# A change to a kernel

A Trainium2 kernel in raw Bass. Each change is traced through the code before it is run; then its result is given, and at the end why.

## The inputs

From the reference program:

~~~python
D_MODEL = 1024
BATCH = 1
SEQ = 256
DEPTH = 2
DEC_BATCH = 8
DEC_SEQ = 8
PAST_LEN = 256
PAGE_SIZE = 128
N_MIXERS = 2
N_ATTN_LAYERS = (DEPTH + 1) // 2
N_RET_LAYERS = DEPTH // 2
ATTN_HEADS = 16
ATTN_HEAD_DIM = 64
ATTN_WIDTH = ATTN_HEADS * ATTN_HEAD_DIM
IDX_HEADS = 8
IDX_DIM = 64
IDX_TOPK_MAX = 256
Q_BLOCK = 128
ROPE_THETA = 10000.0
ATTN_IN = 3 * ATTN_WIDTH + IDX_HEADS * IDX_DIM + IDX_DIM + IDX_HEADS
RET_HEADS = 4
RET_QK_DIM = D_MODEL // RET_HEADS
RET_V_DIM = 2 * D_MODEL // RET_HEADS
RET_CHUNK = 128
RET_IN = 2 * RET_HEADS * RET_QK_DIM + 2 * RET_HEADS * RET_V_DIM
N_EXPERTS = 16
N_GROUPS = 4
EXPERTS_PER_GROUP = N_EXPERTS // N_GROUPS
TOPK_EXPERTS = 2
EXPERT_DIM = D_MODEL // 2
DEEPNORM_ALPHA = (2 * DEPTH) ** 0.25
DEEPNORM_BETA = (8 * DEPTH) ** -0.25
LN_EPS = 1e-5
kernel_name = "hybrid_dsa_retention_moe_step"
F32 = jnp.float32
_drawn_inputs = setup_inputs
def setup_inputs(seed: int = 0) -> dict:
    key = jax.random.key(seed)
    ks = jax.random.split(key, 24)
    n_pages = PAST_LEN // PAGE_SIZE
    used = DEC_BATCH * n_pages
    pool = used + used // 4
    def nrm(k, shape, scale):
        return jax.random.normal(k, shape, F32) * scale
    return {
        'x_prompt': nrm(ks[0], (BATCH, SEQ, D_MODEL), 1.0),
        'x_sample': nrm(ks[1], (DEC_BATCH, DEC_SEQ, D_MODEL), 1.0),
        'cache_k': nrm(ks[2], (N_ATTN_LAYERS, pool, PAGE_SIZE, ATTN_HEADS, ATTN_HEAD_DIM), 1.0),
        'cache_v': nrm(ks[3], (N_ATTN_LAYERS, pool, PAGE_SIZE, ATTN_HEADS, ATTN_HEAD_DIM), 1.0),
        'cache_idx_k': nrm(ks[4], (N_ATTN_LAYERS, pool, PAGE_SIZE, IDX_DIM), 1.0),
        'state_ret': nrm(ks[5], (N_RET_LAYERS, DEC_BATCH, RET_HEADS, RET_QK_DIM, RET_V_DIM), 0.3),
        'page_table': jax.random.permutation(ks[6], pool)[:used].reshape(DEC_BATCH, n_pages).astype(jnp.int32),
        'w_in_attn': nrm(ks[7], (N_ATTN_LAYERS, D_MODEL, ATTN_IN), D_MODEL ** -0.5),
        'w_out_attn': nrm(ks[8], (N_ATTN_LAYERS, ATTN_WIDTH, D_MODEL), ATTN_WIDTH ** -0.5 * DEEPNORM_BETA),
        'w_in_ret': nrm(ks[9], (N_RET_LAYERS, D_MODEL, RET_IN), D_MODEL ** -0.5),
        'ret_norm_gain': 1.0 + nrm(ks[10], (N_RET_LAYERS, RET_HEADS * RET_V_DIM), 0.02),
        'w_out_ret': nrm(ks[11], (N_RET_LAYERS, RET_HEADS * RET_V_DIM, D_MODEL), (RET_HEADS * RET_V_DIM) ** -0.5 * DEEPNORM_BETA),
        'w_router': nrm(ks[12], (D_MODEL, N_EXPERTS), D_MODEL ** -0.5),
        'b_router': nrm(ks[13], (N_EXPERTS,), 0.01),
        'w_exp_gate': nrm(ks[14], (DEPTH, N_EXPERTS, D_MODEL, EXPERT_DIM), D_MODEL ** -0.5),
        'w_exp_up': nrm(ks[15], (DEPTH, N_EXPERTS, D_MODEL, EXPERT_DIM), D_MODEL ** -0.5),
        'w_exp_down': nrm(ks[16], (DEPTH, N_EXPERTS, EXPERT_DIM, D_MODEL), EXPERT_DIM ** -0.5 * DEEPNORM_BETA),
        'ln_gain': 1.0 + nrm(ks[17], (DEPTH, 2, D_MODEL), 0.02),
        'ln_bias': nrm(ks[18], (DEPTH, 2, D_MODEL), 0.02),
    }
def setup_inputs(seed=0):
    import zlib
    import numpy as np
    out = dict(_drawn_inputs(seed))
    spreads = {}
    factors = {'ret_norm_gain': 5.353}
    for name, (base, spread) in spreads.items():
        noise = np.random.default_rng([zlib.crc32(name.encode()), seed]).standard_normal(out[name].shape)
        drawn = base * np.exp(spread * noise) if base else spread * noise
        out[name] = __import__('jax').numpy.asarray(drawn.astype(out[name].dtype))
    for name, factor in factors.items():
        out[name] = (out[name] * factor).astype(out[name].dtype)
    return out
~~~

## The kernel

This version passes the check below. Parts that the changes do not touch are left out, as marked.

~~~python
from contextlib import ExitStack
import numpy as np
import concourse.bass as bass
from concourse import mybir
ALU = mybir.AluOpType
ACT = mybir.ActivationFunctionType
AX = mybir.AxisListType.X
F32 = mybir.dt.float32
F32R = mybir.dt.float32r
I32 = mybir.dt.int32
D = 1024
KC = D // 128
# ... lines 13 to 15 left out
ROWS = [128, 128, 64]
# ... lines 17 to 22 left out
NE, NGRP, EPG, ED = 16, 4, 4, 512
SLOTS = 64
# ... lines 25 to 36 left out
def plan_slots():
    place, before, high, high_before, held = {}, {}, {}, {}, {}
    def load(key, s):
        place[key], before[key], held[s] = s, held.get(s), key
# ... lines 41 to 87 left out
def last_product(unit):
    kind, u = unit
    if kind in ("moe0", "moe1"):
        p, what = u // 6, u % 6 // 2
        return (("gate", "up", "down")[what], int(kind[3]), p) + ((1,) if what == 2 else ())
    return {"in": ("in", IN_ORDER.index(u) if kind == "in" else 0, 2), "cache": ("pv_s", u), "out": ("proj", 0, 2, u),
            "rin": ("rin", u, 2), "rout": ("proj", 1, 2, u // 2)}[kind]
def psum_uses():
    count, use = [0] * 8, {}
    def take(key, bank):
        use[key] = (bank, count[bank])
        count[bank] += 1
    def turn(name):
        for t in range(3):
            for h in range(2):
                take((name, t, h), 2 * t + h)
    def moe(L):
# ... lines 105 to 119 stand in the diff
                    take(("scatter", L, p - 1, j), (6, 7, 5)[j % 3])
            take(("gturn", L, p), 4)
            take(("down", L, p, 0), 6)
            take(("down", L, p, 1), 7)
        for j in range(6):
            take(("scatter", L, NE // 2 - 1, j), (6, 7, 5)[j % 3])
# ... lines 126 to 132 left out
    turn("x0")
# ... lines 134 to 206 left out
USE = psum_uses()
# ... lines 208 to 260 left out
def nth(key, p):
    if isinstance(p, int):
        return USE[key(p)]
# ... lines 264 to 269 stand in the diff
        out[n] = view[:, at:at + w]
        at += w
    return out
class Chain:
    def __init__(self, eng, sem):
        self.eng, self.sem, self.n = eng, sem, 0
    def __call__(self, ins):
        self.n = self.n + 1
        ins.then_inc(self.sem, 1)
        self.eng.wait_ge(self.sem, self.n)
def build(nc, A, O):
    with ExitStack() as ctx:
        def sb(name, width, dt=F32, rows=128):
            return ctx.enter_context(nc.sbuf_tensor(name, [rows, width], dt))
        def sem(name):
            return ctx.enter_context(nc.semaphore(name))
        as_parts = {}
        def sb_with_parts(name, width):
            at = -(-nc.sbuf_base // 32) * 32
            a = sb(name, width)
            assert nc.sbuf_base == at + 4 * width
            as_parts[name] = nc.alloc_sbuf_tensor_at(name + "_parts", [128, width], F32R, offset=at)
            return a
# ... lines 293 to 299 stand in the diff
        stats = sb("stats", 3 * 12 + 3 * 2 + 3 * 4)
        epst = sb("epst", 1)
        pages = sb("pages", NSEQ * 2, I32, 1)
        most = sb("most", 4, I32, 1)
        wrt = sb("wrt", KC * NE)
        bro = sb("bro", NE)
        ARENA = 22030
        narrow = nc.alloc_sbuf_tensor_at("narrow_parts", [128, KC * W_KW], F32R, offset=-(-nc.sbuf_base // 32) * 32)
        arena = sb_with_parts("arena", ARENA)
        bank = [ctx.enter_context(nc.psum_tensor(f"bank{b}", [128, 512], F32)) for b in range(8)]
        X = Xt[:, :].rearrange("p (t d) -> p t d", t=3)
        XT = XTt[:, :].rearrange("p (c t) -> p c t", c=KC)
# ... lines 312 to 320 left out
        def part(width, start=None):
            if start is not None:
                at[0] = start
            a = arena[:, at[0]:at[0] + width]
            at[0] += width
            assert at[0] <= ARENA, at[0]
            return a
# ... lines 328 to 357 left out
        PT = part(1024).rearrange("p (b n) -> p b n", b=2)
        osel = part(256)
        O2 = part(64)
# ... lines 361 to 367 stand in the diff
        rt = [ys[:, i * 3 * NE:(i + 1) * 3 * NE] for i in range(8)]
        gatev = part(3 * NE).rearrange("p (t e) -> p t e", t=3)
        place = part(3 * NE).rearrange("p (t e) -> p t e", t=3)
        chosen = part(3 * NE).rearrange("p (t e) -> p t e", t=3)
# ... lines 372 to 379 stand in the diff
        v = part(3 * RH * RV).rearrange("p (t h n) -> p t h n", t=3, h=RH)
        kt_flat = part(3 * D)
        kt = kt_flat.rearrange("p (t h d) -> p t h d", t=3, h=RH)
# ... lines 383 to 390 left out
        kd = part(D).rearrange("p (h d) -> p h d", h=RH)
# ... lines 392 to 400 left out
        bank_full = [sem(f"bank_full{b}") for b in range(8)]
        bank_free = [sem(f"bank_free{b}") for b in range(8)]
        landed = [sem(f"landed{i}") for i in range(NRING)]
        state_stored = [sem(f"state_stored{s}") for s in range(NSEQ)]
        dve_step, act_step = sem("dve_step"), sem("act_step")
        x_in, com_in, attn_c_in, ret_c_in = sem("x_in"), sem("com_in"), sem("attn_c_in"), sem("ret_c_in")
        router_in, gain_in, pages_in = sem("router_in"), sem("gain_in"), sem("pages_in")
        ln_in = [sem(f"ln_in{j}") for j in range(4)]
        ik_in = sem("ik_in")
        bro_in = sem("bro_in")
        zeroed = sem("zeroed")
        e_used, re_used = sem("e_used"), sem("re_used")
        r_ready, rk_ready = sem("r_ready"), sem("rk_ready")
        tile_stored = [sem(f"tile_stored{t}") for t in range(3)]
        v_stored, y_stored = sem("v_stored"), sem("y_stored")
        relu_used, qib_ready, bias_ready = sem("relu_used"), sem("qib_ready"), sem("bias_ready")
        qb_ready, new_kt = sem("qb_ready"), sem("new_kt")
        max_s, exp_s, p_s, o2_s = sem("max_s"), sem("exp_s"), sem("p_s"), sem("o2_s")
        max_ready, exp_ready, p_ready = sem("max_ready"), sem("exp_ready"), sem("p_ready")
        var_ready, std_ready, x_ready, y_begun = sem("var_ready"), sem("std_ready"), sem("x_ready"), sem("y_begun")
# ... lines 421 to 426 stand in the diff
        qm_ready, kd_ready, go_ready = sem("qm_ready"), sem("kd_ready"), sem("go_ready")
        high_ready, low_ready, first_low_ready, x_high = (sem("high_ready"), sem("low_ready"), sem("first_low_ready"),
                                                          sem("x_high"))
        ro_high, ro_ready, rout_used = sem("ro_high"), sem("ro_ready"), sem("rout_used")
        extra_landed = [sem("extra_landed0"), sem("extra_landed1")]
        ys_high, oht_ready = sem("ys_high"), sem("oht_ready")
        half_ready, silu_ready = sem("half_ready"), sem("silu_ready")
        NIN = len(IN_ORDER)
        block = ctx.enter_context(nc.Block())
        NPAIR = NE // 2
        def wait_full(eng, *key):
            b, n = USE[key]
            eng.wait_ge(bank_full[b], n + 1)
            return bank[b]
        def wait_emptied(eng, *key):
            b, n = USE[key]
            eng.wait_ge(bank_free[b], n + 1)
# ... lines 444 to 485 left out
        def high_part(act, d):
# ... lines 487 to 489 left out
            for k in ([slice(0, 4), slice(4, 8)] if d == 0 else [slice(0, 8)]):
                act.activation(rounded(key)[:, k], weights(key)[:, k], ACT.Copy).then_inc(high_ready, 1)
        def low_part(pool, d):
            key = PARTED[d]
            pool.wait_ge(high_ready, d + 2)
            pool.tensor_tensor(single(weights(key)), weights(key), rounded(key), ALU.subtract).then_inc(low_ready, 1)
# ... lines 496 to 506 left out
        def expert_load(sp, L, j, p, parity=0):
# ... lines 508 to 514 left out
            if isinstance(p, int):
                src = expert_weights(L, what, 2 * p + j % 2)
                sp.wait_ge(bank_full[b], USE[last_product((f"moe{L}", 6 * (p - back) + j))][1] + 1)
            else:
                sp.wait_ge(bank_full[b], k - back * dn + 1)
# ... lines 520 to 538 left out
        def overflow_loads(sp, L):
            S = over[L]
            def body(n, b, e):
                for name, buf in (("gate", 0), ("up", 1), ("down", 0)):
                    src = A["w_exp_" + name][L, bass.ds(e, 1)].rearrange("o (k p) n -> p (o k) n", p=128)
                    sp.wait_ge(S["pe"], n * OV["pe"] + (3 if name == "down" else 1))
                    sp.dma_start(wover[buf].rearrange("p (k n) -> p k n", k=4 if name == "down" else KC), src).then_inc(S[name], 16)
            wait_full(sp, "gate", L, NPAIR - 1)
# ... lines 547 to 549 left out
        def _(sp):
            sp.dma_start(pages[0:1, :], A["page_table"].rearrange("s g -> (s g)").rearrange("(o s) -> o s", o=1)).then_inc(pages_in, 16)
            for t in range(3):
                sp.dma_start(X[0:ROWS[t], t, :], token_rows(A["x_p"], A["x_s"], t)).then_inc(x_in, 16)
            for kind, u in STREAM:
# ... lines 555 to 566 left out
                if kind == "cache":
                    if u == 0:
                        sp.wait_ge(pages_in, 16)
                    for g in range(2):
                        page = sp.value_load(pages[0:1, 2 * u + g:2 * u + g + 1], min_val=0, max_val=A["cache_k"].shape[1] - 1)
                        for j, cache in enumerate((A["cache_k"], A["cache_v"])):
                            src = cache[0, bass.ds(page, 1)].rearrange("o p h d -> p (o h d)")
                            sp.dma_start(slot(where)[:, (2 * j + g) * D:(2 * j + g + 1) * D], src).then_inc(landed[where], 16)
                    continue
                sp.dma_start(weights((kind, u)), unit_source(kind, u)).then_inc(landed[where], 16)
            overflow_loads(sp, 1)
        @block.gpsimd
        def _(pool):
# ... lines 580 to 585 stand in the diff
            pool.memset(epst[:, :], EPS).then_inc(zeroed, 1)
            pool.dma_start(bro[:, :], A["b_router"].rearrange("(o e) -> o e", o=1).to_broadcast([128, NE])).then_inc(bro_in, 16)
            for L in range(2):
                pool.memset(most[0:1, 2 + L:3 + L], 0).then_inc(over[L]["pe"], 1)
            pool.wait_ge(pages_in, 16)
            for s in range(NSEQ):
                for g in range(2):
                    page = pool.value_load(pages[0:1, 2 * s + g:2 * s + g + 1], min_val=0, max_val=A["cache_k"].shape[1] - 1)
                    src = A["cache_idx_k"][0, bass.ds(page, 1)].rearrange("o p d -> p (o d)")
# ... lines 595 to 598 left out
            for t in range(3):
                pool.wait_ge(r_ready, 3 + t + 1)
                pool.dma_start(token_rows(O["ik_p"], O["ik_s"], t), R[0:ROWS[t], t, 0:ID]).then_inc(tile_stored[t], 16)
            for d in (3, 4, 5):
                low_part(pool, d)
            for n in (4, 5):
# ... lines 605 to 607 left out
                for t in range(3):
                    pool.wait_ge(r_ready, 3 * n + t + 1)
                    pool.dma_start(token_rows(O["k_p"], O["k_s"], t)[:, (n - 4) * 512:(n - 3) * 512],
                                   R[0:ROWS[t], t, :]).then_inc(tile_stored[t], 16)
            for t in range(3):
                wait_emptied(pool, "in", 7, t)
                pool.dma_start(token_rows(O["v_p"], O["v_s"], t), V[0:ROWS[t], t, :]).then_inc(v_stored, 16)
            pool.wait_ge(relu_used, IH)
            wait_full(pool, "ikturn", NSEQ - 1)
            ln_load(0)
# ... lines 618 to 623 stand in the diff
            pool.dma_start(gain, A["ret_norm_gain"][0].rearrange("(c p) -> p c", p=128), allow_slow_non_contiguous=True).then_inc(gain_in, 16)
            for n in range(1, 8):
                low_part(pool, NIN + n)
            for s in range(NSEQ):
# ... lines 628 to 636 left out
            pool.wait_ge(kd_ready, NSEQ + 1)
            ln_load(2)
            for n in range(9, 16):
# ... lines 640 to 645 stand in the diff
            for t in range(3):
                pool.wait_ge(tile_stored[t], 3 * 16)
            for b in range(2):
# ... lines 649 to 652 left out
        def wait_expert_landed(eng, L, j, p, parity, half):
            if j >= 2:
                eng.wait_ge(landed[j], p * 16 + LANDED[f"moe{L}", j])
            elif parity:
                eng.wait_ge(extra_landed[j], half * 16 + (NPAIR // 2 * L + 1) * 16)
            else:
                eng.wait_ge(landed[j], half * 16 + LANDED[f"moe{L}", j])
# ... lines 660 to 662 left out
        def experts_pe(pe, L, fill, full):
            def nfill(key, p):
                b, n = nth(key, p)
                pe.wait_ge(bank_free[b], n)
                return bank[b]
            def nemptied(key, p):
                b, n = nth(key, p)
                pe.wait_ge(bank_free[b], n + 1)
# ... lines 671 to 673 left out
            ps = fill(("counts", L))
            pe.matmul(ps[:, 0:3 * NE], C["tri"], chosen.rearrange("p t e -> p (t e)"), start=True, stop=False)
            pe.matmul(ps[:, NE:3 * NE], ones[:, :], chosen[:, 0:2, :].rearrange("p t e -> p (t e)"), start=False, stop=False)
            pe.matmul(ps[:, 2 * NE:3 * NE], ones[:, :], chosen[:, 0, :], start=False, stop=True).then_inc(full(("counts", L)), 1)
            ps = fill(("totals", L))
# ... lines 679 to 696 stand in the diff
                    pe.wait_ge(bank_free[b], n)
                    t, h = j // 2, j % 2
                    r = ROWS[t]
# ... lines 700 to 708 stand in the diff
                        wait_expert_landed(pe, L, 2 * what + j, p, parity, half)
# ... lines 710 to 729 stand in the diff
                    r = ROWS[t]
                    last = pe.transpose(ps[:, t * 128:t * 128 + r], G[0:r, t].rearrange("p j s -> p (j s)"), ident[0:r, 0:r])
                last.then_inc(full(("gturn", L, 0)), 1)
                if not first:
                    scatter(p, lambda x: x - 1, range(3, 6))
                nemptied(lambda x: ("hturn", L, x), p)
                for j in range(2):
                    wait_expert_landed(pe, L, 4 + j, p, parity, half)
                for h in range(2):
                    ps = nfill(lambda x, h=h: ("down", L, x, h), p)
                    for k in range(4):
                        for j in range(2):
# ... lines 742 to 753 stand in the diff
            scatter(NPAIR, lambda x: x - 1)
            def over_body(n, b, e):
                S = over[L]
                def wait_step(eng, k):
                    pe.wait_ge(S[eng], n * OV[eng] + k)
                wait_step("dve", 2)
# ... lines 760 to 767 stand in the diff
                    wait_step(("gate", "up")[what], 16)
                    for k in range(KC):
                        last = pe.matmul(bank[2 + what][0:64, :], xs[:, k, 0:64], wover[what].rearrange("p (k n) -> p k n", k=KC)[:, k, :],
# ... lines 771 to 773 left out
                for m in range(4):
                    last = pe.transpose(bank[4][:, m * 128:(m + 1) * 128], hid[:, m * 128:(m + 1) * 128], ident)
                last.then_inc(S["pe"], 1)
                for t in range(3):
                    r = ROWS[t]
                    last = pe.transpose(bank[5][0:64, t * 128:t * 128 + r], G[0:r, t, 0, :], ident[0:r, 0:r])
                last.then_inc(S["pe"], 1)
                wait_step("act", 3)
                wait_step("down", 16)
# ... lines 783 to 796 left out
            with pe.If(any_over):
                for b in range(8):
                    last_use = max(n for key, (bb, n) in USE.items() if bb == b and before_overflow(key, L))
                    pe.wait_ge(bank_free[b], last_use + 1)
                overflow_loop(pe, over_body)
                pe.wait_ge(over[L]["dve"], (TOK // SLOTS - 1) * NE * OV["dve"])
        @block.tensor
        def _(pe):
            def fill(key):
                b, n = USE[key]
                if n:
                    pe.wait_ge(bank_free[b], n)
                return bank[b]
            def full(key):
                return bank_full[USE[key][0]]
# ... lines 812 to 887 left out
            for n in range(8):
# ... lines 889 to 891 left out
                for t in range(3):
                    halfway = None
                    if n == 0:
                        wait_emptied(pe, "x0", t, 1)
                        wait_emptied(pe, "x0", t, 0)
# ... lines 897 to 899 left out
                    project(fill(("in", n, t)), t, x_parts, parts(key), width_of(key), halfway=halfway).then_inc(full(("in", n, t)), 1)
# ... lines 901 to 1015 left out
            for u in range(2):
                wait_landed(pe, ("out", u))
                for t in range(3):
# ... lines 1019 to 1022 left out
                    project(fill(("proj", 0, t, u)), t, lambda t, _, k: oT[:, k, t * 128:t * 128 + ROWS[t]], [weights(("out", u))]).then_inc(full(("proj", 0, t, u)), 1)
# ... lines 1024 to 1026 left out
            for n in range(8):
                pe.wait_ge(low_ready, NIN + n)
                for t in range(3):
# ... lines 1030 to 1032 left out
                    project(fill(("rin", n, t)), t, x_parts, parts(("rin", n))).then_inc(full(("rin", n, t)), 1)
# ... lines 1034 to 1102 left out
            for n in range(4):
                pe.wait_ge(low_ready, NIN + 8 + n)
                for t in range(3):
                    project(fill(("rin", 8 + n, t)), t, x_parts, parts(("rin", 8 + n))).then_inc(full(("rin", 8 + n, t)), 1)
                    if n:
                        turn_o(n - 1, t)
            for u in range(2):
                banks = [fill(("proj", 1, t, u)) for t in range(3)]
                for kh in range(2):
# ... lines 1112 to 1119 left out
                    for t in range(3):
# ... lines 1121 to 1123 left out
                        elif t == 2:
                            last.then_inc(rout_used, 1)
            turn("x3", 6, route(1))
            experts_pe(pe, 1, fill, full)
        def norm_act(act, j):
            for t in range(3):
                act.wait_ge(var_ready, 3 * j + t + 1)
                r = ROWS[t]
                act.activation(sv[0:r, t, 0:1], mv[0:r, t, 1:2], ACT.Sqrt, bias=epst[0:r, 0:1]).then_inc(std_ready, 1)
        def experts_act(act, L):
            def nth_full(key, p):
                b, n = nth(key, p)
                act.wait_ge(bank_full[b], n + 1)
                return bank[b], bank_free[b]
            act.wait_ge(logit_max, L + 1)
# ... lines 1139 to 1156 stand in the diff
                if not (isinstance(p, int) and p == 0 and L == 0):
                    act.wait_ge(oht_ready, p + NPAIR * L)
                act.activation(GT[:, :], ps[:, 0:TOK], ACT.Copy, accum_out=gs).then_inc(free, 1)
                b, n = nth(lambda x: ("gturn", L, x), p)
                act.wait_ge(bank_free[b], n + 1)
# ... lines 1162 to 1172 stand in the diff
                         (2, lambda: act.activation(sil[0:64, :], bank[2][0:64, :], ACT.Silu)),
                         (4, lambda: act.activation(hT[:, :, 0:64], bank[4][:, :].rearrange("p (m s) -> p m s", m=4)[:, :, 0:64], ACT.Copy)),
                         (5, lambda: act.activation(GT[0:64, :], bank[5][0:64, 0:TOK], ACT.Copy)),
                         (6, lambda: act.activation(ys[0:64, 0:512], bank[6][0:64, :], ACT.Copy)),
                         (7, lambda: act.activation(ys[0:64, 512:1024], bank[7][0:64, :], ACT.Copy))]
# ... lines 1178 to 1183 left out
        def _(act):
            step = Chain(act, act_step)
            def copy(out, in_):
                return act.activation(out, in_, ACT.Copy)
# ... lines 1188 to 1219 left out
            act.dma_start(arena[:, 2 * D:2 * D + sum(ATTN_C.values())], A["c_attn"]).then_inc(attn_c_in, 16)
# ... lines 1221 to 1349 left out
            def round_gated(n, t):
                wait_emptied(act, "oturn", n, t)
                cols, high = gated_places(n, t)
                copy(single(high), rlow[n][:, :, cols]).then_inc(ro_high, 1)
# ... lines 1354 to 1371 left out
        def bass_step(a, start, count, stride, width):
            part, _ = a.ap[0], a.ap[1]
            return bass.AP(a.tensor, a.offset + start, [list(part), [stride, count], [1, width]])
        def experts_dve(dve, L, step):
            def nth_full(key, p):
                b, n = nth(key, p)
                dve.wait_ge(bank_full[b], n + 1)
                return bank[b], bank_free[b]
# ... lines 1380 to 1398 left out
            dve.tensor_copy(e3[0:64, 2, :], ps[0:64, 2 * NE:3 * NE]).then_inc(freed(("router", L)), 1)
            wait_emptied(dve, "router", L)
            step(dve.tensor_reduce(one[0], e3, AX, ALU.max))
            dve.tensor_tensor(e3, e3, over16(one[0]), ALU.subtract).then_inc(logit_max, 1)
# ... lines 1403 to 1433 left out
            step(dve.tensor_scalar(chosen, sel3, TAKEN, None, ALU.is_equal))
            step(dve.tensor_tensor(gatev, e3, chosen, ALU.mult))
            dve.tensor_tensor(chosen, chosen, over16(C["valid"]), ALU.mult).then_inc(chosen_ready, 1)
            step(dve.tensor_reduce(one[1], gatev, AX, ALU.add))
            step(dve.reciprocal(one[2], one[1]))
            step(dve.tensor_tensor(gatev, gatev, over16(one[2]), ALU.mult))
            ps = wait_full(dve, "counts", L)
            dve.wait_ge(chosen_ready, L + 1)
            dve.scalar_tensor_tensor(out=place, in0=ps[:, 0:3 * NE].rearrange("p (t e) -> p t e", t=3), scalar=1.0, in1=chosen,
                                     op0=ALU.add, op1=ALU.mult).then_inc(freed(("counts", L)), 1)
# ... lines 1444 to 1463 stand in the diff
                    t, h = j // 2, j % 2
# ... lines 1465 to 1488 stand in the diff
                for h in range(2):
                    ps, free = nth_full(lambda x, h=h: ("down", L, x, h), p)
                    dve.wait_ge(ys_high, p * 2 + (2 * NPAIR * L + h + 1))
                    half = slice(h * 512, (h + 1) * 512)
# ... lines 1493 to 1510 stand in the diff
            S = over[L]
# ... lines 1512 to 1523 stand in the diff
                dve.tensor_tensor(hid[0:64, :], sil[0:64, :], bank[3][0:64, :], ALU.mult).then_inc(S["dve"], 1)
                for j in range(6):
                    dve.wait_ge(S["pe"], n * OV["pe"] + 9 + j)
                    t, h = j // 2, j % 2
                    y = Y[0:ROWS[t], t, h * 512:(h + 1) * 512]
                    dve.tensor_tensor(y, y, bank[OVER_BANK[j]][0:ROWS[t], :], ALU.add).then_inc(S["dve"], 1)
            with dve.If(overflow_any(dve, L)):
                overflow_loop(dve, over_body)
                dve.wait_ge(S["dve"], (TOK // SLOTS - 1) * NE * OV["dve"])
        @block.vector
        def _(dve):
            step = Chain(dve, dve_step)
            def rope(x, y, a, table, nh, d, r, used, ready):
                cos = table[0:r, 0, :].unsqueeze(1).to_broadcast([r, 2 * nh, d // 2])
# ... lines 1538 to 1587 left out
            def low_x(name, count):
                for t in range(3):
                    for h in range(2):
# ... lines 1591 to 1595 left out
                        dve.tensor_tensor(single(low), ps[:, :].rearrange("p (c t) -> p c t", c=4)[:, :, 0:r], single(high),
                                          ALU.subtract).then_inc(freed((name, t, h)), 1)
            low_x("x0", 0)
            for i, k in enumerate((slice(0, 4), slice(4, 8))):
                dve.wait_ge(high_ready, i + 1)
                w = weights(PARTED[0])[:, k]
                dve.tensor_tensor(single(w), w, rounded(PARTED[0])[:, k], ALU.subtract).then_inc(first_low_ready, 1)
# ... lines 1603 to 1606 left out
            dve.tensor_tensor(WP[0:64], AC["wsel"][0:64].rearrange("p (s t) -> p s t", s=NSEQ),
                              ps[0:64, 0:64].unsqueeze(1).to_broadcast([64, NSEQ, 64]), ALU.mult).then_inc(freed(("wspread",)), 1)
# ... lines 1609 to 1662 left out
            def scale(n):
# ... lines 1664 to 1668 left out
                dve.tensor_tensor(view, view, small[:, c + 6:c + 8].unsqueeze(2).to_broadcast([128, 2, nk]), ALU.mult).then_inc(p_ready, 1)
            for n in range(16):
# ... lines 1671 to 1677 left out
                dve.tensor_tensor(view, ps[:, 0:2 * nk].rearrange("p (j k) -> p j k", j=2),
                                  bias_p[:, qt, 0:nk].unsqueeze(1).to_broadcast([128, 2, nk]), ALU.add).then_inc(freed(("attn", qt, cc, par)), 1)
# ... lines 1680 to 1694 left out
            for s in range(NSEQ + 2):
# ... lines 1696 to 1723 left out
                if 0 < s <= NSEQ:
                    b = s - 1
                    ps = wait_full(dve, "pv_s", b)
                    dve.tensor_tensor(osel.rearrange("p (h d) -> p h d", h=4), ps[:, 0:256].rearrange("p (h d) -> p h d", h=4),
                                      AC["hsel"].unsqueeze(2).to_broadcast([128, 4, HD]), ALU.mult).then_inc(freed(("pv_s", b)), 1)
# ... lines 1729 to 1802 left out
            dve.tensor_tensor(kp, kp, RC["kdecay"].unsqueeze(2).to_broadcast([128, 2 * RH, RQ]), ALU.mult).then_inc(kd_ready, 1)
# ... lines 1804 to 1858 left out
            def gained(n, t):
# ... lines 1860 to 1865 left out
                dve.tensor_tensor(rlow[n][:, :, cols], ps[:, :].rearrange("p (c t) -> p c t", c=4)[:, :, 0:r],
                                  gain[:, 4 * n:4 * n + 4].unsqueeze(2).to_broadcast([128, 4, r]), ALU.mult).then_inc(freed(("oturn", n, t)), 1)
            def gated_low(n, t):
                dve.wait_ge(ro_high, 3 * n + t + 1)
                cols, high = gated_places(n, t)
                dve.tensor_tensor(single(rlow[n][:, :, cols]), rlow[n][:, :, cols], single(high),
                                  ALU.subtract).then_inc(ro_ready, 1)
# ... lines 1873 to 1914 left out
~~~

## The check

Each version is built for the chip and then run in the instruction-level simulator with its race detector on. The run must end, and the outputs must be finite and agree with the reference within bounds. A version can fail by a data race, a semaphore race, a deadlock, NaN or inf, wrong values, a read of memory that it has not written, or a refusal by the build. The simulator fills memory that was never written with NaN and refuses most reads of bytes that still belong to an earlier tile.

## Change 1, to the kernel above

~~~diff
--- before.py
+++ after.py
@@ -105,15 +105,15 @@
         take(("router", L), 6)
         take(("counts", L), 7)
         take(("totals", L), 4)
-        def gather(p):
-            take(("gather", L, p, 0), 0)
-            take(("gather", L, p, 1), 1)
+        def gather(g):
+            for q in range(4):
+                take(("gather", L, g, q), q % 2)
         gather(0)
         for p in range(NE // 2):
             take(("gate", L, p), 2)
             take(("up", L, p), 3)
-            if p < NE // 2 - 1:
-                gather(p + 1)
+            if p % 2 and p < NE // 2 - 1:
+                gather((p + 1) // 2)
             take(("hturn", L, p), 4)
             if p:
                 for j in range(6):
@@ -264,6 +264,12 @@
     (b, n1), (_, n2) = USE[key(1)], USE[key(2)]
     assert all(USE[key(i)] == (b, n1 + (i - 1) * (n2 - n1)) for i in range(1, NE // 2 - 1))
     return b, p * (n2 - n1) + (2 * n1 - n2)
+def nth_group(key, g):
+    if isinstance(g, int):
+        return USE[key(g)]
+    (b, n1), (_, n2) = USE[key(1)], USE[key(2)]
+    assert all(USE[key(i)] == (b, n1 + (i - 1) * (n2 - n1)) for i in range(1, NE // 4))
+    return b, g * (n2 - n1) + (2 * n1 - n2)
 def columns(view, names):
     out, at = {}, 0
     for n, w in names.items():
@@ -293,7 +299,7 @@
         def single(a):
             return bass.AP(as_parts[a.tensor.name][:, :].tensor, a.offset, [list(d) for d in a.ap])
         ring = sb_with_parts("ring", NRING * SLOT)
-        Xt = sb("Xt", 3 * D)
+        Xt = sb_with_parts("Xt", 3 * D)
         XTt = sb_with_parts("XTt", KC * TOK)
         com = sb("com", sum(COMMON.values()))
         ones = sb("ones", 128)
@@ -361,7 +367,7 @@
         rept = part(256).rearrange("p (b n) -> p b n", b=2)
         oT = XT
         Y = part(3 * D, 2 * D).rearrange("p (t d) -> p t d", t=3)
-        OH = part(3 * 128).rearrange("p (t j s) -> p t j s", t=3, j=2)
+        OH = part(3 * 256).rearrange("p (t j s) -> p t j s", t=3, j=4)
         G = part(3 * 128).rearrange("p (t j s) -> p t j s", t=3, j=2)
         GT = part(TOK)
         ys = part(D)
@@ -372,8 +378,10 @@
         yslow, OHT, gs = part(D), part(TOK), part(8)[:, 0:1]
         extra = [part(SLOT), part(SLOT)]
         wover = extra
-        xs = XTt[:, 0:KC * 128].rearrange("p (c s) -> p c s", c=KC)
-        sil, hid, hT = [XTt[:, KC * 128 + i * 512:KC * 128 + (i + 1) * 512] for i in range(3)]
+        XH = part(3 * D).rearrange("p (t d) -> p t d", t=3)
+        xs = XTt[:, 0:KC * 256].rearrange("p (c s) -> p c s", c=KC)
+        sil = XTt[:, KC * 256:KC * 256 + 512]
+        hid, hT = part(512), part(512)
         hT = hT.rearrange("p (m s) -> p m s", m=4)
         RC = columns(part(sum(RET_C.values()), 0), RET_C)
         at[0] = max(at[0], 2 * D)
@@ -421,6 +429,7 @@
         logit_max, logit_exp, chosen_ready, most_ready = (sem("logit_max"), sem("logit_exp"), sem("chosen_ready"),
                                                           sem("most_ready"))
         oh_ready, g_ready = sem("oh_ready"), sem("g_ready")
+        x_rounded, x_rest = sem("x_rounded"), sem("x_rest")
         over = [{e: sem(f"over_{e}{L}") for e in ("gate", "up", "down", "pe", "act", "dve")} for L in range(2)]
         sto_stored = [sem("sto_stored0"), sem("sto_stored1")]
         rvar, rstd, rnmr, o_ready = sem("rvar"), sem("rstd"), sem("rnmr"), sem("o_ready")
@@ -580,6 +589,14 @@
             def ln_load(j):
                 for dst, src in ((lng, A["ln_gain"]), (lnb, A["ln_bias"])):
                     pool.dma_start(dst, src[j // 2, j % 2:j % 2 + 1, :].to_broadcast([128, D])).then_inc(ln_in[j], 16)
+            def rest_of_x(L):
+                for t in range(3):
+                    r = ROWS[t]
+                    for h in range(2):
+                        wait_full(pool, f"x{2 * L + 1}", t, h)
+                    pool.wait_ge(x_rounded, 3 * L + t + 1)
+                    pool.wait_ge(y_begun, 3 * L + t + 1)
+                    pool.tensor_tensor(single(X[0:r, t, :]), X[0:r, t, :], single(XH[0:r, t, :]), ALU.subtract).then_inc(x_rest, 1)
             pool.memset(ones[:, :], 1.0).then_inc(zeroed, 1)
             pool.memset(qib, 0.0).then_inc(zeroed, 1)
             pool.memset(QB, 0.0).then_inc(zeroed, 1)
@@ -618,6 +635,7 @@
             pool.wait_ge(v_stored, 3 * 16)
             pool.wait_ge(x_ready, 3)
             ln_load(1)
+            rest_of_x(0)
             low_part(pool, NIN)
             pool.wait_ge(x_ready, 6)
             pool.dma_start(arena[:, 0:sum(RET_C.values())], A["c_ret"]).then_inc(ret_c_in, 16)
@@ -640,6 +658,7 @@
                 low_part(pool, NIN + n)
             pool.wait_ge(x_ready, 9)
             ln_load(3)
+            rest_of_x(1)
             for t in range(3):
                 pool.wait_ge(x_ready, 9 + t + 1)
                 pool.dma_start(token_rows(O["y_p"], O["y_s"], t), X[0:ROWS[t], t, :]).then_inc(y_stored, 16)
@@ -679,18 +698,19 @@
             for u in range(3):
                 last = pe.matmul(ps[:, 0:NE], ones[:, :], chosen[:, u, :], start=(u == 0), stop=(u == 2))
             last.then_inc(full(("totals", L)), 1)
-            def gather(p, q):
-                key = (lambda i: lambda x: ("gather", L, x + (0 if q is None else 1), i))
-                x = p if q is None else q
-                pe.wait_ge(oh_ready, p + (NPAIR * L + 1))
-                for h in range(2):
-                    ps = nfill(key(h), x) if q is not None else fill(("gather", L, 0, h))
-                    for c in range(4):
+            def gather(g):
+                pe.wait_ge(oh_ready, g + (NPAIR // 2 * L + 1))
+                for q in range(4):
+                    b, n = nth_group(lambda x, q=q: ("gather", L, x, q), g)
+                    pe.wait_ge(bank_free[b], n)
+                    for c in range(2):
                         for t in range(3):
-                            r, d = ROWS[t], slice((4 * h + c) * 128, (4 * h + c + 1) * 128)
-                            last = pe.matmul(ps[:, c * 128:(c + 1) * 128], X[0:r, t, d], OH[0:r, t].rearrange("p j s -> p (j s)"),
-                                             start=(t == 0), stop=(t == 2))
-                    last.then_inc(full(("gather", L, 0, h)), 1)
+                            r, d = ROWS[t], slice((2 * q + c) * 128, (2 * q + c + 1) * 128)
+                            to = single(OH[0:r, t].rearrange("p j s -> p (j s)"))
+                            for i, x in enumerate((XH, X)):
+                                last = pe.matmul(bank[b][:, c * 256:(c + 1) * 256], single(x[0:r, t, d]), to,
+                                                 start=(t == i == 0), stop=(t == 2 and i == 1))
+                    last.then_inc(bank_full[b], 1)
             def scatter(q, key_p, tiles=range(6)):
                 for j in tiles:
                     b, n = nth(lambda x, j=j: ("scatter", L, key_p(x), j), q)
@@ -700,9 +720,15 @@
                     to, half = single(OHT[:, t * 128:t * 128 + r]), slice(h * 512, (h + 1) * 512)
                     pe.matmul(bank[b][0:r, :], to, single(ys[:, half]), start=True, stop=False)
                     pe.matmul(bank[b][0:r, :], to, single(yslow[:, half]), start=False, stop=True).then_inc(bank_full[b], 1)
-            def pair(p, parity, half, first=False, final=False):
-                for h in range(2):
-                    nemptied(lambda x, h=h: ("gather", L, x, h), p)
+            def scatter_after_down(p):
+                nemptied(lambda x: ("down", L, x - 1, 0), p)
+                nemptied(lambda x: ("down", L, x - 1, 1), p)
+                scatter(p, lambda x: x - 1, range(3))
+            def pair(p, parity, half, group, first=False, final=False):
+                if not parity:
+                    for q in range(4):
+                        b, n = nth_group(lambda x, q=q: ("gather", L, x, q), group)
+                        pe.wait_ge(bank_free[b], n + 1)
                 for what in range(2):
                     ps = nfill(lambda x: (("gate", "up")[what], L, x), p)
                     for j in range(2):
@@ -710,20 +736,21 @@
                     for k in range(KC):
                         for j in range(2):
                             w = extra[j].rearrange("p (k n) -> p k n", k=KC) if parity and what == 0 else expert_slot(2 * what + j)
-                            last = pe.matmul(ps[64 * j:64 * j + 64, :], xs[:, k, 64 * j:64 * j + 64], w[:, k, :],
+                            x0 = 128 * parity + 64 * j
+                            last = pe.matmul(ps[64 * j:64 * j + 64, :], xs[:, k, x0:x0 + 64], w[:, k, :],
                                              start=(k == 0), stop=(k == KC - 1))
                     last.then_inc(full((("gate", "up")[what], L, 0)), 1)
-                if not final:
-                    gather(p + 1, p)
+                if parity and not final:
+                    gather(group + 1)
+                elif not first and not final:
+                    scatter_after_down(p)
                 nemptied(lambda x: ("up", L, x), p)
                 ps = nfill(lambda x: ("hturn", L, x), p)
                 for m in range(4):
                     last = pe.transpose(ps[:, m * 128:(m + 1) * 128], hid[:, m * 128:(m + 1) * 128], ident)
                 last.then_inc(full(("hturn", L, 0)), 1)
-                if not first:
-                    nemptied(lambda x: ("down", L, x - 1, 0), p)
-                    nemptied(lambda x: ("down", L, x - 1, 1), p)
-                    scatter(p, lambda x: x - 1, range(3))
+                if parity or final:
+                    scatter_after_down(p)
                 pe.wait_ge(g_ready, p + (NPAIR * L + 1))
                 ps = nfill(lambda x: ("gturn", L, x), p)
                 for t in range(3):
@@ -742,12 +769,13 @@
                             last = pe.matmul(ps[64 * j:64 * j + 64, :], hT[:, k, 64 * j:64 * j + 64],
                                              expert_slot(4 + j)[:, k, h * 512:(h + 1) * 512], start=(k == 0), stop=(k == 3))
                     last.then_inc(full(("down", L, 0, h)), 1)
-            gather(0, None)
-            pair(0, 0, 0, first=True)
+            pe.wait_ge(x_rest, 3 * (L + 1))
+            gather(0)
+            pair(0, 0, 0, 0, first=True)
             with pe.Fori(0, NPAIR // 2 - 1) as i:
-                pair(i * 2 + 1, 1, i)
-                pair(i * 2 + 2, 0, i + 1)
-            pair(NPAIR - 1, 1, NPAIR // 2 - 1, final=True)
+                pair(i * 2 + 1, 1, i, i)
+                pair(i * 2 + 2, 0, i + 1, i + 1)
+            pair(NPAIR - 1, 1, NPAIR // 2 - 1, NPAIR // 2 - 1, final=True)
             nemptied(lambda x: ("gturn", L, x), NPAIR - 1)
             for h in range(2):
                 nemptied(lambda x, h=h: ("down", L, x, h), NPAIR - 1)
@@ -760,8 +788,9 @@
                 for c in range(KC):
                     for t in range(3):
                         r = ROWS[t]
-                        last = pe.matmul(bank[0][:, c * 64:(c + 1) * 64], X[0:r, t, c * 128:(c + 1) * 128], OH[0:r, t, 0, :],
-                                         start=(t == 0), stop=(t == 2))
+                        for i, x in enumerate((XH, X)):
+                            last = pe.matmul(bank[0][:, c * 64:(c + 1) * 64], single(x[0:r, t, c * 128:(c + 1) * 128]),
+                                             single(OH[0:r, t, 0, :]), start=(t == i == 0), stop=(t == 2 and i == 1))
                 last.then_inc(S["pe"], 1)
                 wait_step("act", 1)
                 for what in range(2):
@@ -1139,18 +1168,22 @@
             act.activation(rt[0], rt[0], ACT.Exp).then_inc(logit_exp, 1)
             act.wait_ge(x_ready, 6 * L + 3)
             for t in range(3):
+                act.activation(single(XH[0:ROWS[t], t, :]), X[0:ROWS[t], t, :], ACT.Copy).then_inc(x_rounded, 1)
                 act.activation(Y[0:ROWS[t], t, :], X[0:ROWS[t], t, :], ACT.Copy, scale=ALPHA).then_inc(y_begun, 1)
-            def columns_in(key, p):
-                ps, free = nth_full(key, p)
-                act.activation(xs[:, 4:8, :], ps[:, :].rearrange("p (c s) -> p c s", c=4), ACT.Copy).then_inc(free, 1)
-            def pair(p, final=False):
+            def columns_in(g):
+                for q in (1, 3):
+                    b, n = nth_group(lambda x, q=q: ("gather", L, x, q), g)
+                    act.wait_ge(bank_full[b], n + 1)
+                    act.activation(xs[:, 2 * q:2 * q + 2, :], bank[b][:, :].rearrange("p (c s) -> p c s", c=2),
+                                   ACT.Copy).then_inc(bank_free[b], 1)
+            def pair(p, gathered=None):
                 ps, free = nth_full(lambda x: ("gate", L, x), p)
                 if not (isinstance(p, int) and p == 0):
                     b, n = nth(lambda x: ("up", L, x), p)
                     act.wait_ge(bank_free[b], n)
                 act.activation(sil, ps[:, :], ACT.Silu).then_inc(free, 1)
-                if not final:
-                    columns_in(lambda x: ("gather", L, x + 1, 1), p)
+                if gathered is not None:
+                    columns_in(gathered)
                 ps, free = nth_full(lambda x: ("hturn", L, x), p)
                 act.activation(hT, ps[:, :].rearrange("p (m s) -> p m s", m=4), ACT.Copy).then_inc(free, 1)
                 ps, free = nth_full(lambda x: ("gturn", L, x), p)
@@ -1162,11 +1195,12 @@
                 for h in range(2):
                     ps, free = nth_full(lambda x, h=h: ("down", L, x, h), p)
                     act.activation(single(ys[:, h * 512:(h + 1) * 512]), ps[:, :], ACT.Identity, scale=gs).then_inc(ys_high, 1)
-            columns_in(lambda x: ("gather", L, x, 1), 0)
+            columns_in(0)
             pair(0)
-            with act.Fori(1, NPAIR - 1) as p:
-                pair(p)
-            pair(NPAIR - 1, final=True)
+            with act.Fori(0, NPAIR // 2 - 1) as i:
+                pair(i * 2 + 1, i + 1)
+                pair(i * 2 + 2)
+            pair(NPAIR - 1)
             S = over[L]
             def over_body(n, b, e):
                 moves = [(1, lambda: act.activation(xs[:, :, 0:64], bank[0][:, :].rearrange("p (c s) -> p c s", c=KC), ACT.Copy)),
@@ -1444,20 +1478,23 @@
             wait_emptied(dve, "counts", L)
             step(dve.tensor_scalar(place, place, 1.0, None, ALU.subtract))
             iota = C["iota"]
-            def onehots(p):
-                for t in range(3):
-                    last = dve.tensor_tensor(OH[:, t], iota[:, 0:SLOTS].unsqueeze(1).to_broadcast([128, 2, SLOTS]),
-                                             place[:, t, pair_of(p)].unsqueeze(2).to_broadcast([128, 2, SLOTS]), ALU.is_equal)
+            def onehots(g):
+                four_of = slice(4 * g, 4 * g + 4) if isinstance(g, int) else bass.ds(g * 4, 4)
+                for t in range(3):
+                    last = dve.tensor_tensor(single(OH[:, t]), iota[:, 0:SLOTS].unsqueeze(1).to_broadcast([128, 4, SLOTS]),
+                                             place[:, t, four_of].unsqueeze(2).to_broadcast([128, 4, SLOTS]), ALU.is_equal)
                 last.then_inc(oh_ready, 1)
-            def gates(p):
-                for t in range(3):
-                    last = dve.tensor_tensor(G[:, t], OH[:, t], gatev[:, t, pair_of(p)].unsqueeze(2).to_broadcast([128, 2, SLOTS]), ALU.mult)
+            def gates(p, parity):
+                for t in range(3):
+                    last = dve.tensor_tensor(G[:, t], single(OH[:, t, 2 * parity:2 * parity + 2]), gatev[:, t, pair_of(p)].unsqueeze(2).to_broadcast([128, 2, SLOTS]), ALU.mult)
                 last.then_inc(g_ready, 1)
             def pair_of(p):
                 return slice(2 * p, 2 * p + 2) if isinstance(p, int) else bass.ds(p * 2, 2)
-            def columns_in(key, p):
-                ps, free = nth_full(key, p)
-                dve.tensor_copy(xs[:, 0:4, :], ps[:, :].rearrange("p (c s) -> p c s", c=4)).then_inc(free, 1)
+            def columns_in(g):
+                for q in (0, 2):
+                    b, n = nth_group(lambda x, q=q: ("gather", L, x, q), g)
+                    dve.wait_ge(bank_full[b], n + 1)
+                    dve.tensor_copy(xs[:, 2 * q:2 * q + 2, :], bank[b][:, :].rearrange("p (c s) -> p c s", c=2)).then_inc(bank_free[b], 1)
             def add_rows(key_p, p):
                 for j in range(6):
                     ps, free = nth_full(lambda x, j=j: ("scatter", L, key_p(x), j), p)
@@ -1465,24 +1502,26 @@
                     r = ROWS[t]
                     y = Y[0:r, t, h * 512:(h + 1) * 512]
                     dve.tensor_tensor(y, y, ps[0:r, :], ALU.add).then_inc(free, 1)
-            def pair(p, first=False, final=False):
-                if not final:
-                    nth_full(lambda x: ("gather", L, x, 0), p)
-                    nth_full(lambda x: ("gather", L, x, 1), p)
+            def pair(p, parity, group, first=False, final=False):
+                if parity and not final:
+                    for q in (2, 3):
+                        b, n = nth_group(lambda x, q=q: ("gather", L, x, q), group)
+                        dve.wait_ge(bank_full[b], n + 1)
                     dve.wait_ge(g_ready, p + (NPAIR * L + 1))
-                    onehots(p + 1)
+                    onehots(group + 1)
                 ps, free = nth_full(lambda x: ("up", L, x), p)
                 b, n = nth(lambda x: ("gate", L, x), p)
                 dve.wait_ge(bank_free[b], n + 1)
                 dve.tensor_tensor(hid, sil, ps[:, :], ALU.mult).then_inc(free, 1)
-                if not final:
-                    columns_in(lambda x: ("gather", L, x + 1, 0), p)
+                if parity and not final:
+                    columns_in(group + 1)
                 if not first:
                     add_rows(lambda x: x - 1, p)
                 if not final:
                     nth_full(lambda x: ("gturn", L, x), p)
-                    dve.wait_ge(oh_ready, p + (NPAIR * L + 2))
-                    gates(p + 1)
+                    if parity:
+                        dve.wait_ge(oh_ready, group + (NPAIR // 2 * L + 2))
+                    gates(p + 1, 1 - parity)
                 b, n = nth(lambda x: ("gturn", L, x), p)
                 dve.wait_ge(bank_free[b], n + 1)
                 dve.tensor_scalar(single(OHT[:, :]), GT[:, :], 0.0, None, ALU.is_gt).then_inc(oht_ready, 1)
@@ -1493,18 +1532,19 @@
                     dve.scalar_tensor_tensor(out=single(yslow[:, half]), in0=ps[:, :], scalar=gs, in1=single(ys[:, half]),
                                              op0=ALU.mult, op1=ALU.subtract).then_inc(free, 1)
             onehots(0)
-            dve.wait_ge(oh_ready, NPAIR * L + 1)
-            gates(0)
+            dve.wait_ge(oh_ready, NPAIR // 2 * L + 1)
+            gates(0, 0)
             ps = wait_full(dve, "totals", L)
             dve.tensor_reduce(one[7][:, 0:1], ps[:, 0:NE], AX, ALU.max).then_inc(freed(("totals", L)), 1)
             wait_emptied(dve, "totals", L)
             dve.tensor_copy(most[0:1, L:L + 1], one[7][0:1, 0:1]).then_inc(most_ready, 1)
-            columns_in(lambda x: ("gather", L, x, 0), 0)
-            pair(0, first=True)
+            columns_in(0)
+            pair(0, 0, 0, first=True)
             dve.wait_ge(y_begun, 3 * (L + 1))
-            with dve.Fori(1, NPAIR - 1) as p:
-                pair(p)
-            pair(NPAIR - 1, final=True)
+            with dve.Fori(0, NPAIR // 2 - 1) as i:
+                pair(i * 2 + 1, 1, i)
+                pair(i * 2 + 2, 0, i + 1)
+            pair(NPAIR - 1, 1, NPAIR // 2 - 1, final=True)
             add_rows(lambda x: x - 1, NPAIR)
             for j in range(3, 6):
                 wait_emptied(dve, "scatter", L, NPAIR - 1, j)
@@ -1512,12 +1552,12 @@
             def over_body(n, b, e):
                 dve.wait_ge(S["pe"], n * OV["pe"] + 1)
                 for t in range(3):
-                    last = dve.tensor_tensor(OH[:, t, 0, :], iota[:, bass.ds(b * SLOTS, SLOTS)],
+                    last = dve.tensor_tensor(single(OH[:, t, 0, :]), iota[:, bass.ds(b * SLOTS, SLOTS)],
                                              place[:, t, bass.ds(e, 1)].to_broadcast([128, SLOTS]), ALU.is_equal)
                 last.then_inc(S["dve"], 1)
                 dve.wait_ge(S["dve"], n * OV["dve"] + 1)
                 for t in range(3):
-                    last = dve.tensor_tensor(G[:, t, 0, :], OH[:, t, 0, :], gatev[:, t, bass.ds(e, 1)].to_broadcast([128, SLOTS]), ALU.mult)
+                    last = dve.tensor_tensor(G[:, t, 0, :], single(OH[:, t, 0, :]), gatev[:, t, bass.ds(e, 1)].to_broadcast([128, SLOTS]), ALU.mult)
                 last.then_inc(S["dve"], 1)
                 dve.wait_ge(S["pe"], n * OV["pe"] + 4)
                 dve.wait_ge(S["act"], n * OV["act"] + 2)
~~~

### Trace

1. Hunks in order.
- `psum_uses`: gather becomes four quarters on banks 0 and 1, taken once per group of four experts.
- `nth_group`: new index rule.
- `Xt`: gains an F32R view.
- `OH`: widens to j=4.
- `XH`, `hid`, `hT`: go into the arena. `xs` takes 256 columns per chunk, and `sil` moves.
- Semaphores `x_rounded`, `x_rest`.
- GpSimd: `rest_of_x`, called twice.
- PE: `gather(g)`, `scatter_after_down`, `pair` with parity and group, the loop, and the overflow gather.
- ACT: the `XH` write, `columns_in(g)`, and a loop over i.
- DVE: `onehots(g)`, `gates(p, parity)`, `columns_in(g)`, and the loop and overflow lines.

2. Bank counts. Calls are `gather(0)`, then `(p + 1) // 2` for p=1,3,5, giving groups 1, 2, 3. In each group bank 0 gets q=0,2 and bank 1 gets q=1,3, two uses per bank. If group 0, q=0 has count c, group 1 has c+2 and group 2 has c+4. `nth_group` then gives `g*2 + c`, and the assertion over `range(1, 4)` holds. Scatter keys stay on 6, 7, 5, before `take(("down", L, p, 0), 6)`. PE still issues scatter tiles before down in both parities, so the relative order in each bank agrees.

3. Space and shapes. From `Y = part(3*D, 2*D)`: Y ends at 5120, OH at 5888, G 6272, GT 6592, ys 7616, three 48s 7760, yslow 8784, OHT 9104, gs 9112. An expert slot holds 8*512=4096 words; if SLOT is that, extra ends at 17304, XH 20376, hid 20888, hT 21400, below 22030. In XTt, `xs` takes 2048 and `sil` 2048..2560, and KC*TOK = 8*320 = 2560. It fits exactly.

4. Does `XH` alias live bytes? ACT writes it after `act.wait_ge(x_ready, 6 * L + 3)`, when the layer's norm has written X, so the compute chain feeding that norm is finished. A store still reading the arena (V, or the retention state) would be another matter: the GpSimd `v_stored` wait does not bind ACT. Where V and the state staging lie is left out, as are the waits for the first extra loads. This remains an unseen risk, not a finding.

5. In-place overwrite of X. Readers before it are the transposes, the rounding, and the ALPHA copy. `rest_of_x` waits `wait_full(pool, f"x{2 * L + 1}", t, h)` for both halves, `x_rounded >= 3L+t+1` and `y_begun >= 3L+t+1`. ACT increments each once per t, so L=0 needs 1, 2, 3 and L=1 needs 4, 5, 6. PE waits `x_rest >= 3(L+1)`: 3, then 6. The residual lives in Y already. The final output DMA waits `x_ready` 10..12, after X is rewritten. All readers are covered.

6. Can GpSimd arrive too late? `rest_of_x(0)` follows `x_ready >= 3` and comes before `low_part(pool, NIN)`, so it waits on nothing produced by the expert phase. `rest_of_x(1)` follows `x_ready >= 9`, past every retention `low_part` shown. Both happen before PE needs them.

7. Are the F32R operands legal and written? `XH` is written through `single` by ACT, X through `single` by GpSimd, and OH through `single` by DVE. GpSimd touches SBUF only. Tile 2 uses rows 0..63, the same rows that are written. `start=(t == i == 0)` is true only for t=0, i=0. The Trainium skill says that clears flags, not data, over the whole bank: the c=1 start comes after c=0 has finished, so no partial sum is lost. Two 256-column blocks fill one bank of 512. High plus rest keeps the precision, and the one-hots are exact.

8. Group 0 and pair 0. `onehots(0)` raises oh_ready to 1, and PE fills q0, q1. q2 waits for q0 freed by DVE `columns_in(0)`; q3 waits for q1 freed by ACT `columns_in(0)`. DVE first does `gates(0, 0)` and totals; the totals matmul was issued by PE before the gather. Nothing circular there.

9. Pair 1 (i=0, parity 1). DVE waits q2, q3 full of group 0 and g_ready 2, then runs `onehots(1)`, giving oh_ready 2. Those waits cover the gather's and `gates(1, 1)`'s reads of OH. PE issues gate and up, then `gather(1)`, waiting oh_ready 2. q2 needs DVE's `columns_in(1)`, which follows hid, which needs ACT's sil and a full up bank, both available before the gather. ACT runs sil, then q1, q3. DVE meets `add_rows` only after its columns, while PE reaches `scatter_after_down` after the gather and hturn. No circle.

10. Pair 2 (parity 0). PE waits all four quarters emptied, and gate/up read `x0 = 64j`. `scatter_after_down` comes before `nemptied(up)`; it needs the down banks of pair 1, freed by DVE at the end of its pair 1. DVE then does hid and `add_rows`, freeing banks for scatter tiles 3..5. `gates(3, 1)` reads OH slots 2..3 without a new wait, but DVE already waited for that group: `group + 2` in pair 1 is 2, exactly `onehots(1)`.

11. The last trips. i=2: pair 5 loads group 3 (experts 12..15), and pair 6 consumes parity 0. Pair 7 is final, reads columns 128..255, and makes no gather, onehots or gates. ACT's `pair(NPAIR - 1)` passes no group, matching. Per layer there are 4 onehots and 8 gates, so `NPAIR // 2 * L` and `NPAIR * L` offsets agree.

12. Overwrites of work buffers. `xs` for the next group is written after its gather is full; PE issued the odd gate/up earlier, and the Trainium skill says matmuls complete in program order. `hid` is written after up p is full, behind the hturn transposes of p-1. `hT` is written after hturn p, behind down p-1. `sil` waits for the preceding up to be freed. Bank 0 is freed only by DVE and bank 1 only by ACT, so no count mixes incrementers.

13. Overflow. OH slot j=0 is written F32R and read by G through `single`. `xs[:, :, 0:64]` matches what the overflow gate/up reads, and X, XH stay intact until then. The body of `before_overflow` is left out.

14. Weighing. No fault follows from the printed lines. The riskiest new access is the in-place rest of X, closed by `wait_full` with the `x_rounded` and `y_begun` waits, and on the PE side by `pe.wait_ge(x_rest, 3 * (L + 1))`. What stays open is a race between `XH`, `hid` or `hT` and an unseen DMA reading the upper arena. The forecast is a pass.

Verdict before the run: it passes the check (chance of passing: 75 in 100).

### Result

The version passed the check. It also gave the right result on a Trainium2 chip.

## Why change 1 passed

A near version read memory that it had not written, or went out of bounds:

~~~text
RuntimeError: Attempt to read data for sbuf tensor arena (id: 21) accessed memory that's potentially conflicting with
  - arena_parts_53 (line 297, 
~~~

From that version to this one:

~~~diff
--- before.py
+++ after.py
@@ -1487,5 +1487,5 @@
             def gates(p, parity):
                 for t in range(3):
-                    last = dve.tensor_tensor(G[:, t], OH[:, t, 2 * parity:2 * parity + 2], gatev[:, t, pair_of(p)].unsqueeze(2).to_broadcast([128, 2, SLOTS]), ALU.mult)
+                    last = dve.tensor_tensor(G[:, t], single(OH[:, t, 2 * parity:2 * parity + 2]), gatev[:, t, pair_of(p)].unsqueeze(2).to_broadcast([128, 2, SLOTS]), ALU.mult)
                 last.then_inc(g_ready, 1)
             def pair_of(p):
@@ -1558,5 +1558,5 @@
                 dve.wait_ge(S["dve"], n * OV["dve"] + 1)
                 for t in range(3):
-                    last = dve.tensor_tensor(G[:, t, 0, :], OH[:, t, 0, :], gatev[:, t, bass.ds(e, 1)].to_broadcast([128, SLOTS]), ALU.mult)
+                    last = dve.tensor_tensor(G[:, t, 0, :], single(OH[:, t, 0, :]), gatev[:, t, bass.ds(e, 1)].to_broadcast([128, SLOTS]), ALU.mult)
                 last.then_inc(S["dve"], 1)
                 dve.wait_ge(S["pe"], n * OV["pe"] + 4)
~~~

The easiest place to break is the one-hot buffer `OH`. The change makes DVE write it through the F32R view, `single(OH[:, t])` in `onehots` and `single(OH[:, t, 0, :])` in `over_body`, because PE now multiplies `single(x[0:r, t, d])` by it. `single` returns an access pattern on the separate tensor in `as_parts`, laid over the same bytes as `arena`. So every read of `OH` must change name with its writer.

PE's gather does. So does `gates`, with `single(OH[:, t, 2 * parity:2 * parity + 2])`, and the overflow's `single(OH[:, t, 0, :])`.

The near version kept `OH[:, t, 2 * parity:2 * parity + 2]` and `OH[:, t, 0, :]`. Its message refuses a read of `arena` that conflicts with `arena_parts_53`. The message does not name the reading instruction; only the two reads of `OH` differ, and `gates(0, 0)` comes first, so it is likely the one. The rule comes from that message and the check's description: most reads under one tensor of bytes last written under the other are refused. In the kernel before the change both sides of `OH` used the plain name, which protected it.

X follows the same rule: GpSimd writes `single(X[0:r, t, :])` and the gathers read it through `single`, after `pe.wait_ge(x_rest, 3 * (L + 1))`.

The trace in hindsight. The forecast was right. Step 7 came nearest: it lists the F32R writers of `XH`, X and OH. Step 13 notes that the overflow's G reads `OH` through `single`. Neither says a plain read would be refused, and step 10 checks only the order of `gates`, not its view.

Step 6 is false: "it waits on nothing produced by the expert phase". `rest_of_x` waits on `x_rounded` and `y_begun`, both raised in `experts_act`; they precede the gathers, so no circle forms.

Step 12 is false beyond the gathers: "bank 1 only by ACT". `low_x("x0", 0)` has DVE free `(name, t, h)` for h=1, and `("x0", 0, 1)` is bank 1.

Steps 4 and 13 left unseen lines open; the simulator reported no race there. The result on the chip was right as well.

To carry over. When a change makes a buffer's writer use an overlaid view of another dtype, check that every reader of those bytes, the elementwise ones and the overflow path included, uses the same view.
